# A change to a kernel

A Trainium2 kernel in Tile for eight cores. Each change is traced through the code before it is run; then its result is given, and at the end why.

## The inputs

From the reference program:

~~~python
D_MODEL = 2048
BATCH = 1
SEQ = 256
DEPTH = 1
CHUNK = 64
Q_BLOCK = 128
D_CONV = D_MODEL // 2
CONV_GROUPS = 8
CONV_K = 3
QK_NOPE = 128
QK_ROPE = 64
V_HEAD = 128
MLA_HEADS = (D_MODEL // 2) // V_HEAD
D_ATTN_OUT = MLA_HEADS * V_HEAD
Q_LORA = D_MODEL // 4
KV_LORA = D_MODEL // 4
ROPE_THETA = 10000.0
D_MIX = D_CONV + D_ATTN_OUT
IN_SPLIT_SIZES = (D_CONV, D_CONV, D_CONV, Q_LORA, KV_LORA, QK_ROPE)
IN_COLS = sum(IN_SPLIT_SIZES)
PEER_HEADS = 8
PEER_N_KEYS = 128
PEER_N_EXPERTS = PEER_N_KEYS * PEER_N_KEYS
PEER_QDIM = 256
PEER_TOPK = 16
PEER_TOKEN_BLOCK = 128
N_MOD = 6
EPS = 1e-6
NEG_INF = -1e30
kernel_name = 'hybrid_conv_mla_peer_adaln_block'
_drawn_inputs = setup_float32
def setup_float32(seed: int = 0) -> dict:
    key = jax.random.key(0)
    ks = jax.random.split(key, 20)
    f32 = jnp.float32
    nrm = lambda k, shape, s: jax.random.normal(k, shape, f32) * s
    gain = lambda k, shape: 1.0 + 0.02 * jax.random.normal(k, shape, f32)
    L = DEPTH
    return {
        'x': jax.random.normal(ks[0], (BATCH, SEQ, D_MODEL), f32),
        'c': jax.random.normal(ks[1], (BATCH, D_MODEL), f32),
        'w_ada': nrm(ks[2], (L, D_MODEL, N_MOD * D_MODEL), 0.5 * D_MODEL ** -0.5),
        'b_ada': nrm(ks[3], (L, N_MOD * D_MODEL), 0.02),
        'g_norm_mix': gain(ks[4], (L, D_MODEL)),
        'w_in': nrm(ks[5], (L, D_MODEL, IN_COLS), D_MODEL ** -0.5),
        'conv_w': nrm(ks[6], (L, CONV_K, D_CONV), CONV_K ** -0.5),
        'g_q_lat': gain(ks[7], (L, Q_LORA)),
        'w_uq': nrm(ks[8], (L, Q_LORA, MLA_HEADS * (QK_NOPE + QK_ROPE)), Q_LORA ** -0.5),
        'g_kv_lat': gain(ks[9], (L, KV_LORA)),
        'w_ukv': nrm(ks[10], (L, KV_LORA, MLA_HEADS * (QK_NOPE + V_HEAD)), KV_LORA ** -0.5),
        'g_out_conv': gain(ks[11], (L, D_CONV)),
        'g_out_attn': gain(ks[12], (L, D_ATTN_OUT)),
        'w_out': nrm(ks[13], (L, D_MIX, D_MODEL), D_MIX ** -0.5),
        'g_norm_ffn': gain(ks[14], (L, D_MODEL)),
        'peer_w_q': nrm(ks[15], (L, D_MODEL, PEER_HEADS * PEER_QDIM), D_MODEL ** -0.5),
        'peer_sub_keys': nrm(ks[16], (L, PEER_HEADS, 2, PEER_N_KEYS, PEER_QDIM // 2), (PEER_QDIM // 2) ** -0.5),
        'peer_u': nrm(ks[17], (L, PEER_N_EXPERTS, D_MODEL), D_MODEL ** -0.5),
        'peer_v': nrm(ks[18], (L, PEER_N_EXPERTS, D_MODEL), PEER_HEADS ** -0.5),
        'g_final': gain(ks[19], (D_MODEL,)),
    }
def setup_float32(seed=0):
    import zlib
    import numpy as np
    out = dict(_drawn_inputs(seed))
    spreads = {}
    factors = {'g_norm_mix': 6.227,
     'g_q_lat': 8.0,
     'g_kv_lat': 8.0,
     'g_out_conv': 53.746,
     'g_out_attn': 21.419,
     'g_norm_ffn': 24.758,
     'g_final': 24.733}
    for name, (base, spread) in spreads.items():
        noise = np.random.default_rng([zlib.crc32(name.encode()), seed]).standard_normal(out[name].shape)
        drawn = base * np.exp(spread * noise) if base else spread * noise
        out[name] = __import__('jax').numpy.asarray(drawn.astype(out[name].dtype))
    for name, factor in factors.items():
        out[name] = (out[name] * factor).astype(out[name].dtype)
    return out
def setup_inputs():
    return {k: jnp.asarray(v).astype(jnp.bfloat16) for k, v in setup_float32(0).items()}
~~~

## The kernel

This version passes the check below. Parts that the changes do not touch are left out, as marked.

~~~python
import numpy as np
from concourse import mybir
import concourse.bass as bass
BF = mybir.dt.bfloat16
F32 = mybir.dt.float32
U32 = mybir.dt.uint32
AF = mybir.ActivationFunctionType
ALU = mybir.AluOpType
AX = mybir.AxisListType
ALL = ("core_a", "core_b", "hbm")
GRP = [list(range(8))]
EPS = 1e-6
BIG = 1e30
SETA = "natural_log_exp_and_others"
def input_shard_spec():
    return {
# ... lines 17 to 25 left out
        "peer_sub_keys": (None, ALL, None, None, None),
# ... lines 27 to 29 left out
def _tables():
# ... lines 31 to 33 left out
    rope = np.concatenate([cos, cos, -sin, sin], 0).astype(np.float32)
# ... lines 35 to 51 left out
    return rope, sel, tab, sqt
def kernel(tc, ins, outs):
    nc = tc.nc
    V, S, T, G = nc.vector, nc.scalar, nc.tensor, nc.gpsimd
    out = outs[0]
    def exchange(items, kind, split=False):
        with tc.collective(replica_groups=GRP, shared_outs=[o for o, _, _ in items], sems=len(items) if split else 1) as cc:
            if split:
                incs = [cc.remote_dma_broadcast_einops(o, i, remote_sem=r, **{kind: pat}) for r, (o, i, pat) in zip(cc.sems, items)]
                for r, n, (o, _, _) in zip(cc.sems, incs, items):
                    cc.wait_inc(r, n, acquire=[o])
                return
            (r,) = cc.sems
            tot = 0
            for o, i, pat in items:
                tot += cc.remote_dma_broadcast_einops(o, i, remote_sem=r, **{kind: pat})
            cc.wait_inc(r, tot, acquire=[o for o, _, _ in items])
    rope_np, sel_np, tab_np, sqt_np = _tables()
    rope_d = nc.inline_tensor(rope_np, name="ropetab")
    tab_d = nc.inline_tensor(tab_np, name="tabtab")
    sqt_d = nc.inline_tensor(sqt_np, name="sqttab")
    sel_d = nc.inline_tensor(sel_np, name="seltab")
    pid = nc.sync.partition_id()
    from contextlib import ExitStack
    es = ExitStack()
    psT = es.enter_context(tc.psum_pool(name="psT", bufs=2))
    psA = es.enter_context(tc.psum_pool(name="psA", bufs=5))
    psWcm = tc.psum_pool(name="psW", bufs=1)
    psW = psWcm.__enter__()
    WRM = psW.tile([128, 512], F32, name="WRM")
    tpn = [0]
    psX = []
    def tp():
        tpn[0] += 1
        if psX and tpn[0] % 3 == 0:
            return psX[0].tile([128, 1024], BF, name="tpx", tag="tpx")
        return psT.tile([128, 1024], BF, name="tp", tag="tp")
    def pa():
        return psA.tile([128, 512], F32, name="pa", tag="pa")
    P = es.enter_context(tc.sbuf_pool(name="P", bufs=1, side="left"))
    F2cm = tc.sbuf_pool(name="F2", bufs=1, side="left")
    F2 = F2cm.__enter__()
    F1cm = tc.sbuf_pool(name="F1", bufs=1, side="right")
    F1 = F1cm.__enter__()
    es.enter_context(tc.manual_schedule())
    IOTF = P.tile([128, 128], F32, name="IOTF")
    IOT = P.tile([128, 128], BF, name="IOT")
    GD = P.tile([1, 64], BF, name="GD")
    gate_n = [0]
    def gate(ap):
        n = gate_n[0]
        gate_n[0] += 1
        nc.sync.dma_start(out=GD[0:1, n:n + 1], in_=ap)
    RT1 = P.tile([32, 128], BF, name="RT1")
    S.dma_start(out=RT1[0:16], in_=ins["c"][0].rearrange("(k p) -> k p", p=128))
    S.dma_start(out=RT1[16:32], in_=ins["g_norm_mix"][0].rearrange("(k p) -> k p", p=128))
    X = F1.tile([128, 2, 2048], BF, name="X")
# ... lines 109 to 117 stand in the diff
    load_ada(F2, 0, "adm", 3)
    load_ada(F2, 1, "adm", 3)
    winv = ins["w_in"][0].rearrange("(k p) n -> p k n", p=128)
    WL = F1.tile([128, 16, 128], BF, name="WL")
    nc.sync.dma_start(out=WL[:], in_=winv[:, :, bass.ds(3072 + pid * 128, 128)])
    S.preload_act_table_set(SETA)
    IDF = P.tile([128, 128], F32, name="IDF")
    V.memset(IDF[:], 0.0)
    G.affine_select(out=IDF[:], in_=IDF[:], pattern=[[-1, 128]], compare_op=ALU.not_equal, fill=1.0, base=0, channel_multiplier=1)
    RTB = P.tile([12, 128], BF, name="RTB")
    RT2 = P.tile([32, 128], BF, name="RT2")
    V.memset(RT2[:], 0.0)
    bav = ins["b_ada"][0].rearrange("(a x) -> a x", a=6)
    pidG = nc.gpsimd.partition_id()
    for b in range(2):
        G.dma_start(out=RTB[6 * b:6 * b + 6], in_=bav[:, bass.ds(pidG * 256 + b * 128, 128)])
    G.dma_start(out=RT2[0:2], in_=ins["g_norm_ffn"][0].rearrange("(k p) -> k p", p=128))
    G.dma_start(out=RT2[4:8], in_=ins["g_q_lat"][0].rearrange("(k p) -> k p", p=128))
    G.dma_start(out=RT2[8:12], in_=ins["g_kv_lat"][0].rearrange("(k p) -> k p", p=128))
    G.dma_start(out=RT2[2:4], in_=ins["g_final"][:].rearrange("(k p) -> k p", p=128))
    G.dma_start(out=RT2[12:13], in_=ins["g_out_conv"][:, :])
    G.dma_start(out=RT2[13:14], in_=ins["g_out_attn"][:, :])
    G.dma_start(out=RT2[14:17], in_=ins["conv_w"][0])
    IDB = P.tile([128, 128], BF, name="IDB")
    V.tensor_copy(out=IDB[:], in_=IDF[:])
    ONEF = P.tile([128, 128], F32, name="ONEF")
    V.memset(ONEF[:], 1.0)
    ONEB = P.tile([128, 128], BF, name="ONEB")
    V.memset(ONEB[:], 1.0)
    EPST = P.tile([128, 1], F32, name="EPST")
    V.memset(EPST[:], EPS)
    QM = P.tile([1, 128], BF, name="QM")
    V.memset(QM[:, 0:64], 1.0)
    V.memset(QM[:, 64:128], 0.0)
    KM = P.tile([1, 256], BF, name="KM")
    V.memset(KM[:, 0:192], 0.0)
    V.memset(KM[:, 192:256], -BIG)
    pidV = nc.vector.partition_id()
    def rsqrt(dst, src, tmp, n):
        S.activation(out=tmp, in_=src, func=AF.Ln, scale=1.0 / n, bias=EPST[:src.shape[0], 0:1])
        S.activation(out=dst, in_=tmp, func=AF.Exp, scale=-0.5)
    def warm(n):
        for _ in range(n):
            T.matmul(WRM[:], lhsT=IDB[:], rhs=IDB[:, None, :].to_broadcast([128, 4, 128]), start=True, stop=True)
    tp1 = tp()
    T.transpose(tp1[:, 0:32], RT1[:], IDB[0:32, 0:32])
    VT1 = P.tile([128, 32], F32, name="VT1")
    V.tensor_copy(out=VT1[:], in_=tp1[:, 0:32])
    cc_ = P.tile([128, 16], F32, name="cc_")
    CHL = P.tile([128, 16, 2], BF, name="CHL")
    V.tensor_scalar_max(cc_[:], VT1[:, 0:16], -80.0)
    S.activation(out=cc_[:], in_=cc_[:], func=AF.Exp, scale=-1.0)
    V.tensor_scalar_add(cc_[:], cc_[:], 1.0)
    V.reciprocal(out=cc_[:], in_=cc_[:])
    V.tensor_tensor(out=cc_[:], in0=cc_[:], in1=VT1[:, 0:16], op=ALU.mult)
    V.tensor_copy(out=CHL[:, :, 0], in_=cc_[:])
    V.tensor_tensor(out=CHL[:, :, 1], in0=cc_[:], in1=CHL[:, :, 0], op=ALU.subtract)
    MODL = P.tile([128, 6, 2], F32, name="MODL")
    VTB = P.tile([128, 12], F32, name="VTB")
    def gemv_half(a, ps, hf):
        for b in range(2):
            for k in range(8 * hf, 8 * hf + 8):
                T.matmul(ps[b][:, 0:2], lhsT=AD[a][:, k, b * 128:(b + 1) * 128], rhs=CHL[:, k], start=k == 0, stop=k == 15)
    def mod_fin(a, ps):
        for b in range(2):
            V.tensor_reduce(out=MODL[:, a, b:b + 1], in_=ps[b][:, 0:2], axis=AX.X, op=ALU.add)
        V.tensor_tensor(out=MODL[:, a], in0=MODL[:, a], in1=VTB[:].rearrange("p (b a) -> p a b", b=2)[:, a], op=ALU.add)
    def mod_part(a):
        ps = [pa(), pa()]
        gemv_half(a, ps, 0)
        gemv_half(a, ps, 1)
        mod_fin(a, ps)
    warm(9)
    psm0 = [pa(), pa()]
    gemv_half(0, psm0, 0)
    tp2 = tp()
    T.transpose(tp2[:, 0:12], RTB[:], IDB[0:12, 0:12])
    V.tensor_copy(out=VTB[:], in_=tp2[:, 0:12])
    gemv_half(0, psm0, 1)
    mod_fin(0, psm0)
    psm1 = [pa(), pa()]
    gemv_half(1, psm1, 0)
    gemv_half(1, psm1, 1)
    mod_fin(1, psm1)
    MODG = P.tile([128, 8, 4], F32, name="MODG")
    exchange([(MODG[:], MODL[:, 0:2].rearrange("p a b -> p (a b)"), "R p f -> S p R f")], "repeat")
    gate(MODL[0:1, 1, 0:1].bitcast(BF)[:, 0:1])
    tp3 = tp()
    T.transpose(tp3[:, 0:32], RT2[:], IDB[0:32, 0:32])
    VT2 = P.tile([128, 32], F32, name="VT2")
    V.tensor_copy(out=VT2[:], in_=tp3[:, 0:32])
    GLC = P.tile([128, 1], F32, name="GLC")
    V.tensor_copy(out=GLC[:], in_=VT2[:, bass.ds(pidV + 4, 1)])
    nc.sync.dma_start(out=X[:, 0], in_=xv[:, 0])
    nc.sync.dma_start(out=X[:, 1], in_=xv[:, 1])
    WR = F1.tile([128, 16, 64], BF, name="WR")
    nc.sync.dma_start(out=WR[:], in_=winv[:, :, 4096:4160])
    WUQ = F2.tile([128, 4, 256], BF, name="WUQ")
    WUK = F2.tile([128, 4, 256], BF, name="WUK")
    nc.sync.dma_start(out=WUQ[:, :, 0:192], in_=ins["w_uq"][0].rearrange("(r i) n -> i r n", i=128))
    nc.sync.dma_start(out=WUK[:], in_=ins["w_ukv"][0].rearrange("(r i) n -> i r n", i=128))
    XO = F2.tile([128, 2, 256], BF, name="XO")
    nc.sync.dma_start(out=XO[:], in_=xv[:, :, bass.ds(pid * 256, 256)])
    SEL = P.tile([16, 384], F32, name="SEL")
    nc.sync.dma_start(out=SEL[:], in_=sel_d[:, :])
    ROPE = F2.tile([128, 256], F32, name="ROPE")
    nc.sync.dma_start(out=ROPE[:], in_=rope_d[:, :])
    WC = F1.tile([128, 3, 16, 128], BF, name="WC")
    nc.sync.dma_start(out=WC[:, 1], in_=winv[:, :, bass.ds(1024 + pid * 128, 128)])
    nc.sync.dma_start(out=WC[:, 2], in_=winv[:, :, bass.ds(2048 + pid * 128, 128)])
    XT = F1.tile([128, 16, 2, 128], BF, name="XT")
    A1 = P.tile([128, 8, 2], F32, name="A1")
    A1f = A1[:].rearrange("p r b -> p (r b)")
    SHB = P.tile([128, 16, 2], BF, name="SHB")
    ZH = F1.tile([128, 16, 257], BF, name="ZH")
    WH = F1.tile([128, 16, 128], BF, name="WH")
    WLo = F1.tile([128, 16, 128], BF, name="WLo")
    RH2 = F1.tile([128, 16, 128], BF, name="RH2")
    def x_half(u):
        for hf in range(2):
            t = tp()
            for j in range(8):
                k = hf * 8 + j
                T.transpose(t[:, j * 128:(j + 1) * 128], X[:, u, k * 128:(k + 1) * 128], IDB[:])
            (V.tensor_copy if hf or u else S.copy)(out=XT[:, hf * 8:hf * 8 + 8, u], in_=t[:].rearrange("p (j t) -> p j t", j=8))
    warm(5)
    V.tensor_scalar_add(A1[:], MODG[:, :, 2:4], 1.0)
    V.tensor_tensor(out=A1[:], in0=A1[:], in1=VT1[:, 16:32].rearrange("p (r b) -> p r b", b=2), op=ALU.mult)
    shv = MODG[:, :, 0:2]
    shh = SHB[:, :, 0].rearrange("p (r b) -> p r b", b=2)
    w32s = []
    def w_mult(g):
        ks = slice(4 * g, 4 * g + 4)
        w32 = F1.tile([128, 4, 128], F32, name="w32", bufs=2)
        w32s.append(w32)
        V.tensor_tensor(out=w32[:], in0=WL[:, ks], in1=A1f[:, ks, None].to_broadcast([128, 4, 128]), op=ALU.mult)
        S.copy(out=WH[:, ks], in_=w32[:])
    def w_lo(g, eng):
        ks = slice(4 * g, 4 * g + 4)
        eng.tensor_tensor(out=WLo[:, ks], in0=w32s[g][:], in1=WH[:, ks], op=ALU.subtract)
    for g in range(4):
        w_mult(g)
        if g == 1:
            w_lo(0, V)
            w_lo(1, G)
    V.tensor_copy(out=shh, in_=shv)
    w_lo(2, V)
    w_lo(3, G)
    V.tensor_tensor(out=SHB[:, :, 1].rearrange("p (r b) -> p r b", b=2), in0=shv, in1=shh, op=ALU.subtract)
    V.tensor_copy(out=ZH[:, :, 256].rearrange("p (r b) -> p r b", b=2), in_=shv)
    def zh(g, eng):
        ks = slice(4 * g, 4 * g + 4)
        eng.tensor_tensor(out=ZH[:, ks, 0:256], in0=XT[:, ks].rearrange("p k u t -> p k (u t)"), in1=A1f[:, ks, None].to_broadcast([128, 4, 256]), op=ALU.mult)
    x_half(0)
    SQJ = F1.tile([128, 2048], BF, name="SQJ")
    ss1 = P.tile([128, 2], F32, name="ss1")
    lt2 = P.tile([128, 2], F32, name="lt2")
    S.activation(out=SQJ[:], in_=X[:, 0], func=AF.Square, accum_out=ss1[:, 0:1])
    S.activation(out=SQJ[:], in_=X[:, 1], func=AF.Square, accum_out=ss1[:, 1:2])
    rsqrt(ss1[:], ss1[:], lt2[:], 2048.0)
    warm(6)
    r32 = F1.tile([128, 16, 64], F32, name="r32")
    G.tensor_tensor(out=r32[:], in0=WR[:], in1=A1f[:, :, None].to_broadcast([128, 16, 64]), op=ALU.mult)
    def xk(k):
        return XT[:, k].rearrange("p u t -> p (u t)")
    BC = P.tile([128, 8], F32, name="BC")
    pL = pa()
    pB_ = pa()
    for k in range(16):
        T.matmul(pB_[:, 0:2], lhsT=WL[:, k], rhs=SHB[:, k], start=k == 0, stop=k == 15)
    def lat_mm(u, ks=range(16)):
        for k in ks:
            T.matmul(pL[:, u * 128:(u + 1) * 128], lhsT=WH[:, k], rhs=XT[:, k, u], start=k == 0, stop=False)
            T.matmul(pL[:, u * 128:(u + 1) * 128], lhsT=WLo[:, k], rhs=XT[:, k, u], start=False, stop=k == 15)
    DG = F1.tile([128, 2, 128], F32, name="DG")
    RS = F1.tile([128, 256], F32, name="RS")
    pr = pa()
    x_half(1)
    lat_mm(0)
    V.tensor_reduce(out=BC[:, 0:1], in_=pB_[:, 0:2], axis=AX.X, op=ALU.add)
    V.tensor_tensor(out=BC[:, 5:6], in0=BC[:, 0:1], in1=GLC[:], op=ALU.mult)
    zh(2, V)
    zh(0, G)
    for u in range(2):
        V.tensor_scalar_mul(DG[:, u], IDF[:], ss1[:, u:u + 1])
    zh(3, V)
    lat_mm(1, range(12))
    T.matmul(pr[:, 256:512], lhsT=ONEF[:], rhs=DG[:].rearrange("p u t -> p (u t)"), start=True, stop=True)
    lat_mm(1, range(12, 16))
    S.copy(out=RH2[:, :, 0:64], in_=r32[:])
    G.tensor_tensor(out=RH2[:, :, 64:128], in0=r32[:], in1=RH2[:, :, 0:64], op=ALU.subtract)
    G.tensor_copy(out=WUQ[:, :, 192:224], in_=WUQ[:, :, 160:192])
    G.tensor_copy(out=WUQ[:, :, 224:256], in_=WUQ[:, :, 128:160])
    S.copy(out=RS[:], in_=pr[:, 256:512])
    Lr = F1.tile([128, 256], F32, name="Lr")
    Lg = F1.tile([128, 256], F32, name="Lg")
    sqL = F1.tile([128, 256], F32, name="sqL")
    LT = F2.tile([128, 2, 256], BF, name="LT")
    SQ2 = F1.tile([1, 256], F32, name="SQ2")
    V.tensor_tensor(out=Lr[:], in0=pL[:, 0:256], in1=RS[:], op=ALU.mult)
    S.activation(out=LT[:, 0], in_=Lr[:], func=AF.Identity, scale=GLC[:, 0:1], bias=BC[:, 5:6])
    V.tensor_scalar(out=Lg[:], in0=Lr[:], scalar1=BC[:, 0:1], scalar2=GLC[:, 0:1], op0=ALU.add, op1=ALU.mult)
    S.activation(out=sqL[:], in_=Lr[:], func=AF.Square, bias=BC[:, 0:1])
# ... lines 321 to 356 stand in the diff
        eng.tensor_tensor(out=t1[:], in0=ps[0:64, 0:256], in1=ROPE[0:64], op=ALU.mult)
        eng.tensor_tensor(out=t2[:], in0=ps[64:128, 0:256], in1=ROPE[64:128], op=ALU.mult)
        eng.tensor_tensor(out=t1[:], in0=t1[:], in1=t2[:], op=ALU.add)
        return t1
    MC = F2.tile([128, 256], BF, name="MC")
    MA = F2.tile([128, 256], BF, name="MA")
    cgs = F1.tile([128, 256], F32, name="cgs")
    th = F1.tile([128, 256], F32, name="th")
    Z = F1.tile([128, 258], F32, name="Z")
# ... lines 366 to 376 stand in the diff
        T.matmul(pS[:, 258 + u:259 + u], lhsT=SG[:, u * 128:(u + 1) * 128], rhs=SEL[0:8, 0:1], start=True, stop=True)
    T.matmul(pS[:, 0:256], lhsT=SEL[0:8, 128:256], rhs=SG[:], start=True, stop=True)
    pKn, pQr = pa(), pa()
    for r in range(8):
        T.matmul(pKn[:, 0:256], lhsT=WUK[:, r // 2, 0:128], rhs=LG[:, 4 + r // 2, r % 2], start=r == 0, stop=r == 7)
    for r in range(8):
        T.matmul(pQr[:, 0:256], lhsT=WUQ[:, r // 2, 128:256], rhs=LG[:, r // 2, r % 2], start=r == 0, stop=r == 7)
# ... lines 384 to 423 stand in the diff
    mx = F2.tile([128, 2], F32, name="mx")
# ... lines 425 to 434 stand in the diff
        qs = slice(b * 128, b * 128 + 128)
        ps = pss_[b]
        mm = [(QM[:], KM[:, 256 - nk:256]), (QNH[:, qs], KNH[:, 0:nk]), (QNH[:, qs], KNL[:, 0:nk]),
# ... lines 438 to 445 stand in the diff
        V.scalar_tensor_tensor(out=mx[:, b:b + 1], in0=mx[:, b:b + 1], scalar=-1.0, in1=rqs[:, b:b + 1], op0=ALU.mult, op1=ALU.mult)
# ... lines 447 to 453 stand in the diff
        V.reciprocal(out=sm[:, b:b + 1], in_=sm[:, b:b + 1])
# ... lines 455 to 466 stand in the diff
    V.scalar_tensor_tensor(out=yc[:], in0=Z[:, 2:258], scalar=VT2[:, 16:17], in1=yc[:], op0=ALU.mult, op1=ALU.add)
    def gn_sq(src):
        q = F2.tile([128, 256], BF, name="gsq", bufs=2)
        r_ = F2.tile([128, 256], F32, name="gr", bufs=2)
        S.activation(out=q[:], in_=src, func=AF.Square)
        ps = pa()
        T.matmul(ps[:, 0:256], lhsT=ONEB[:], rhs=q[:], start=True, stop=True)
        rsqrt(r_[:], ps[:, 0:256], r_[:], 128.0)
        return r_
    pO = pa()
# ... lines 477 to 501 stand in the diff
    US, UT = {}, {}
    def u_load(i):
        US[i] = UST.tile([128, 2048], BF, name="us", tag="us")
        for c in range(4):
            nc.sync.dma_start(out=US[i][:, c * 512:(c + 1) * 512], in_=ins["peer_u"][0, i * 128:(i + 1) * 128, c * 512:(c + 1) * 512])
    def u_half(i, hf):
        if hf == 0:
            UT[i] = UV.tile([128, 16, 128], BF, name="ut", tag="uv")
        t = tp()
        for k in range(8):
# ... lines 512 to 535 stand in the diff
            T.matmul(pY[b][:, 0:256], lhsT=WO[:, 8 + r, b * 128:(b + 1) * 128], rhs=MGA[:, r], start=r == 0, stop=False)
# ... lines 537 to 542 stand in the diff
        V.tensor_scalar_mul(YI[:, b, 0:256], XNT[:, b], GF[:, b:b + 1])
    pq = pa()
    for b in range(2):
# ... lines 546 to 587 stand in the diff
    V.tensor_copy(out=KT[:], in_=pk[:, 0:256].rearrange("p (s n) -> p s n", s=2))
    PRE = L.tile([128, 16, 256], BF, name="PRE")
    UB = L.tile([128, 16], F32, name="UB")
    def a_half(i, hf):
        if hf == 0:
            AP[i] = pa()
        ps = AP[i]
        for k in range(8 * hf, 8 * hf + 8):
            T.matmul(ps[:, 0:257], lhsT=UT[i][:, k], rhs=yk(k, 257), start=k == 0, stop=k == 15)
        if hf == 1:
            V.tensor_tensor(out=PRE[:, i], in0=ps[:, 0:256], in1=R2[:], op=ALU.mult)
            V.tensor_copy(out=UB[:, i:i + 1], in_=ps[:, 256:257])
    AP = {}
    u_load(3)
    GT = [L.tile([128, 8, 16, 16], BF, name=f"GT{u}") for u in range(2)]
    S2 = L.tile([128, 2, 2, 128], BF, name="S2")
    v16 = L.tile([128, 2, 2, 16], F32, name="v16")
    LSs = L.tile([128, 2, 3, 16], F32, name="LSs")
    b16 = L.tile([128, 2, 16], F32, name="b16")
    zz = L.tile([128, 2], F32, name="zz")
    eb = L.tile([128, 2, 2, 16], F32, name="eb")
    def topk():
        pSc = pa()
        for u in range(2):
            for s in (1, 0):
                o_ = pSc[:, (u * 2 + s) * 128:(u * 2 + s + 1) * 128]
                T.matmul(o_, lhsT=QH[:, s, u * 128:(u + 1) * 128], rhs=KT[:, s], start=True, stop=False)
                T.matmul(o_, lhsT=QL[:, s, u * 128:(u + 1) * 128], rhs=KT[:, s], start=False, stop=True)
        m8 = L.tile([128, 4, 8], F32, name="m8")
        for i in range(4):
            V.max(out=m8[:, i], in_=pSc[:, i * 128:(i + 1) * 128])
        sc = L.tile([128, 2, 2, 128], F32, name="sc")
        scf = sc[:].rearrange("p u s n -> p (u s) n")
        V.tensor_tensor(out=scf, in0=pSc[:].rearrange("p (i n) -> p i n", i=4), in1=m8[:, :, 0:1].to_broadcast([128, 4, 128]), op=ALU.subtract)
        V.tensor_copy(out=S2[:, :, 0], in_=sc[:, :, 1])
        V.tensor_tensor(out=S2[:, :, 1], in0=sc[:, :, 1], in1=S2[:, :, 0], op=ALU.subtract)
        V.tensor_tensor(out=sc[:, :, 1], in0=S2[:, :, 0], in1=S2[:, :, 1], op=ALU.add)
        sd = L.tile([128, 2, 2, 128], F32, name="sd")
        ix = L.tile([128, 2, 16], U32, name="ix")
        cand = L.tile([128, 2, 16, 16], F32, name="cand")
        cd2 = L.tile([128, 2, 16, 16], F32, name="cd2")
# ... lines 629 to 635 left out
        V.tensor_tensor(out=cand[:], in0=v16[:, :, 0, :, None].to_broadcast([128, 2, 16, 16]), in1=v16[:, :, 1, None, :].to_broadcast([128, 2, 16, 16]), op=ALU.add)
# ... lines 637 to 644 left out
        for u in range(2):
            V.tensor_scalar(out=c2s[u], in0=cus[u], scalar1=b16[:, u, 15:16], scalar2=BIG, op0=ALU.is_lt, op1=ALU.mult)
        V.tensor_tensor(out=cd2[:], in0=cd2[:], in1=v16[:, :, 1, None, :].to_broadcast([128, 2, 16, 16]), op=ALU.add)
        V.tensor_reduce(out=LSs[:, :, 2], in_=cd2[:], axis=AX.X, op=ALU.min)
# ... lines 649 to 651 left out
        V.tensor_copy(out=LSs[:, :, 0], in_=ix[:])
    def gates1():
        S.activation(out=eb[:, :, 0], in_=b16[:], func=AF.Exp)
        S.activation(out=eb[:, :, 1], in_=v16[:, :, 0], func=AF.Exp)
        V.tensor_reduce(out=zz[:], in_=eb[:, :, 0], axis=AX.X, op=ALU.add)
        V.reciprocal(out=zz[:], in_=zz[:])
        V.tensor_tensor(out=LSs[:, :, 1], in0=eb[:, :, 1], in1=zz[:, :, None].to_broadcast([128, 2, 16]), op=ALU.mult)
# ... lines 659 to 661 left out
    G.tensor_copy(out=REP[:], in_=SEL[:, 256:384])
    def lists():
        pl = pa()
# ... lines 665 to 667 left out
        V.tensor_copy(out=LS[:].rearrange("p u s j -> p (u s j)"), in_=pl[0:48, 0:256])
        items = [(RH[8 * hl:8 * hl + 8, u], S2[:, u, hl], "R (S j) n -> S R j n") for u in range(2) for hl in range(2)]
        items += [(LD[q][:], LS[16 * q:16 * q + 16], "R a u S j -> S (R a) u j") for q in range(3)]
        exchange(items, "rearrange")
    GSt, Gst = {}, {}
    def g_a(qq):
        u, q = divmod(qq, 4)
        if q == 0:
            GSt[u] = L.tile([128, 8, 16, 16], BF, name="GS", bufs=2)
        j0 = q * 4
        pe2 = pa()
        T.matmul(pe2[:], lhsT=REP[:], rhs=RH[:, u, j0:j0 + 4].rearrange("p j n -> p (j n)"), start=True, stop=True)
        e2 = L.tile([128, 4, 128], BF, name="e2", bufs=2)
        S.activation(out=e2[:], in_=pe2[:].rearrange("p (j n) -> p j n", j=4), func=AF.Exp)
        Rm = L.tile([128, 4, 128], BF, name="Rm", bufs=2)
        P1 = L.tile([128, 4, 128], BF, name="P1", bufs=2)
        for j in range(4):
            V.tensor_scalar(out=P1[:, j], in0=IOT[:], scalar1=LD[0][:, u, j0 + j:j0 + j + 1], scalar2=LD[1][:, u, j0 + j:j0 + j + 1], op0=ALU.is_equal, op1=ALU.mult)
        for j in range(4):
            V.scalar_tensor_tensor(out=Rm[:, j], in0=pe2[:, j * 128:(j + 1) * 128], scalar=LD[2][:, u, j0 + j:j0 + j + 1], in1=e2[:, j], op0=ALU.is_ge, op1=ALU.mult)
        Gst[qq] = (Rm, P1)
    def g_b(qq):
# ... lines 690 to 692 left out
        pgm = pa()
        for j in range(4):
            T.matmul(pgm[:, j * 128:(j + 1) * 128], lhsT=Rm[:, j], rhs=P1[:, j], start=True, stop=True)
        S.copy(out=GSv[:, :, 4 * q:4 * q + 4].rearrange("p i t -> p t i"), in_=pgm[:].rearrange("p (t i) -> p t i", t=4))
        if q == 3:
            exchange([(GT[u][:], GSt[u][:], "R p S a t -> S p R a t")], "rearrange")
    VTl = {}
    def v_load(n):
        q, g = divmod(n, 4)
        VTl[n] = UV.tile([128, 4, 512], BF, name="vt", tag="uv")
        for c in range(4):
            r0 = g * 512 + c * 128
            nc.sync.dma_start(out=VTl[n][:, c], in_=ins["peer_v"][0, r0:r0 + 128, q * 512:(q + 1) * 512])
# ... lines 706 to 709 left out
    def last_prep1():
        XN = L.tile([128, 2, 256], F32, name="XN", tag="qt")
        px = pa()
# ... lines 713 to 715 left out
        S.copy(out=XN[:], in_=px[:].rearrange("p (u d) -> p u d", u=2))
        exchange([(XNF0[:], XN[:], "R (S j) u d -> S (R j) u d")], "rearrange")
    def last_prep1b():
# ... lines 719 to 722 left out
        G.tensor_copy(out=W2[:], in_=TAB[:, 128:264])
    GAl = []
    def last_prep2():
        GC = L.tile([128, 4], F32, name="GC")
        V.tensor_copy(out=GC[:, 0:2], in_=MODL[:, 5])
        V.tensor_copy(out=GC[:, 2:4], in_=VT2[:, 2:4])
        pc_ = pa()
        T.transpose(pc_[0:4, 0:128], GC[:], IDF[:])
        GCT = L.tile([4, 128], F32, name="GCT")
        V.tensor_copy(out=GCT[:], in_=pc_[0:4, 0:128])
        GA = L.tile([32, 128], F32, name="GA")
        GAl.append(GA)
        exchange([(GA[:], GCT[:], "R q p -> S (R q) p")], "repeat")
    def last_prep3():
        GA = GAl[0]
        pg = pa()
        for q in range(4):
            T.matmul(pg[:, q * 128:(q + 1) * 128], lhsT=SQT[:, q * 128:(q + 1) * 128], rhs=GA[:], start=True, stop=True)
        V.tensor_copy(out=GB[:], in_=pg[:])
    hooks = {}
    def at(unit, fn, *a):
        hooks.setdefault(unit, []).append((fn, a))
# ... lines 745 to 753 left out
    at(24, mod_part, 5)
# ... lines 755 to 758 left out
    def gelu(i):
        S.activation(out=PRE[:, i], in_=PRE[:, i], func=AF.Gelu, bias=UB[:, i:i + 1])
    def g_mult(u, i):
        av = PRE[:, i, u * 128:(u + 1) * 128].rearrange("p (r j) -> p r j", r=8)
        V.tensor_tensor(out=av, in0=av, in1=GT[u][:, :, i], op=ALU.mult)
# ... lines 764 to 769 left out
    for i in range(16):
        if i + 1 < 16:
            u_half(i + 1, 0)
        run(2 * i)
        a_half(i, 0)
        if i + 1 < 16:
            u_half(i + 1, 1)
            if i + 4 < 16:
                u_load(i + 4)
        a_half(i, 1)
        run(2 * i + 1)
        if i == 4:
            load_ada(L, 5, "ad5", 1)
# ... lines 783 to 789 left out
    psX.clear()
    psF = [tp()[:].bitcast(F32), tp()[:].bitcast(F32)]
    RPs = {}
    def v_mm(u, q, ps, ks, cols=slice(0, 512)):
        for i in ks:
            T.matmul(ps[:, cols], lhsT=PRE[:, i, u * 128:(u + 1) * 128], rhs=VTl[q * 4 + i // 4][:, i % 4, cols], start=i == 0, stop=i == 15)
    def v_out(u, q, ps, eng):
        PO = L.tile([128, 512], BF, name="PO", bufs=2)
        (S.copy if eng is S else V.tensor_copy)(out=PO[:], in_=ps[:])
        RPs[u, q] = L.tile([128, 512], BF, name="RP", bufs=4)
        exchange([(RPs[u, q][:], PO[:], "R (S j) n -> S (R j) n")], "rearrange")
    def v_chunk(u, q, eng):
        ps = pa()
        v_mm(u, q, ps, range(16))
        v_out(u, q, ps, eng)
    def v_sum(u, q):
        for hf in range(2):
            s = 2 * q + hf
            T.matmul(psF[u][:, 0:256], lhsT=W2[:, 7 - s:135 - s], rhs=RPs[u, q][:, hf * 256:(hf + 1) * 256], start=s == 0, stop=s == 7)
    fst = {}
    def fin_1(u):
        fo = L.tile([128, 256], F32, name="fo", bufs=2)
        fj = L.tile([128, 256], F32, name="fj")
        ss = L.tile([128, 2], F32, name="ss", bufs=2)
        fst[u] = (fo, ss)
        V.tensor_tensor(out=fo[:], in0=psF[u][:, 0:256], in1=GB[:, 0:256], op=ALU.mult)
        V.tensor_tensor(out=fo[:], in0=fo[:], in1=XNF[:, u], op=ALU.add)
        S.activation(out=fj[:], in_=fo[:], func=AF.Square, accum_out=ss[:, 0:1])
        V.tensor_tensor(out=fo[:], in0=fo[:], in1=GB[:, 256:512], op=ALU.mult)
    def fin_2(u):
        fo, ss = fst[u]
        FO = L.tile([128, 256], BF, name="FO", bufs=2)
        ps = pa()
        T.matmul(ps[:, 0:1], lhsT=TAB[:, 0:128], rhs=ss[:, 0:1], start=True, stop=True)
        rsqrt(ss[:, 1:2], ps[:, 0:1], ss[:, 1:2], 1.0)
        V.tensor_scalar_mul(FO[:], fo[:], ss[:, 1:2])
        FG = L.tile([128, 8, 256], BF, name="FG")
        exchange([(FG[:], FO[:], "R p f -> S p R f")], "repeat")
# ... lines 828 to 843 left out
    ps12 = pa()
# ... lines 845 to 854 left out
    es.close()
~~~

## The check

Each version is built for the chip and then run in the instruction-level simulator with its race detector on. The run must end, and the outputs must be finite and agree with the reference within bounds. A version can fail by a data race, a semaphore race, a deadlock, NaN or inf, wrong values, a read of memory that it has not written, or a refusal by the build. The simulator fills memory that was never written with NaN and refuses most reads of bytes that still belong to an earlier tile. Tile gives a tile its slot at its first write; tiles of one tag take their slots in the order in which the code first writes them, while other ready work may be reordered; a deadlock over slots is found when the kernel is built.

## Change 1, to the kernel above

~~~diff
--- before.py
+++ after.py
@@ -109,9 +109,10 @@
     xv = ins["x"][0].rearrange("(u p) d -> p u d", p=128)
     adav = ins["w_ada"][0].rearrange("(k p) n -> p k n", p=128)
     AD = {}
-    def load_ada(pool, a, tag, bufs=2):
-        AD[a] = pool.tile([128, 16, 256], BF, name=f"ad{a}", tag=tag, bufs=bufs)
-        for hf in range(2):
+    def load_ada(pool, a, tag, bufs=2, hfs=(0, 1)):
+        if a not in AD:
+            AD[a] = pool.tile([128, 16, 256], BF, name=f"ad{a}", tag=tag, bufs=bufs)
+        for hf in hfs:
             nc.sync.dma_start(
                 out=AD[a][:, 8 * hf:8 * hf + 8],
                 in_=adav[:, 8 * hf:8 * hf + 8, bass.ds(a * 2048 + pid * 256, 256)])
@@ -321,36 +322,38 @@
     V.tensor_tensor(out=LT[:, 1], in0=Lg[:], in1=LT[:, 0], op=ALU.subtract)
     for k in range(4, 8):
         S.activation(out=ZH[:, k, 0:256], in_=xk(k), func=AF.Identity, scale=A1f[:, k:k + 1])
-    warm(5)
-    pss = pa()
-    T.matmul(pss[0:1, 0:256], lhsT=ONEF[:, 0:1], rhs=sqL[:], start=True, stop=True)
-    V.tensor_copy(out=SQ2[:], in_=pss[0:1, 0:256])
-    def conv_mm(j, p_):
-        for k in range(16):
+    def conv_mm(j, p_, ks=range(16)):
+        for k in ks:
             T.matmul(p_[:, 0:257], lhsT=WC[:, j, k], rhs=ZH[:, k, 0:257], start=k == 0, stop=k == 15)
     pR = pa()
     pRb = pa()
     for k in range(16):
         T.matmul(pRb[0:64, 0:2], lhsT=WR[:, k], rhs=SHB[:, k], start=k == 0, stop=k == 15)
-    for k in range(16):
-        T.matmul(pR[:, 0:256], lhsT=RH2[:, k], rhs=xk(k), start=k == 0, stop=k == 15)
+    for k in range(8):
+        T.matmul(pR[:, 0:256], lhsT=RH2[:, k], rhs=xk(k), start=k == 0, stop=False)
+    pss = pa()
+    T.matmul(pss[0:1, 0:256], lhsT=ONEF[:, 0:1], rhs=sqL[:], start=True, stop=True)
+    V.tensor_copy(out=SQ2[:], in_=pss[0:1, 0:256])
+    for k in range(8, 16):
+        T.matmul(pR[:, 0:256], lhsT=RH2[:, k], rhs=xk(k), start=False, stop=k == 15)
+    pC = pa()
+    conv_mm(1, pC)
     LG = F2.tile([128, 8, 2, 256], BF, name="LG")
     SG = F2.tile([8, 256], F32, name="SG")
     exchange([(LG[:], LT[:], "R p a t -> S p R a t"), (SG[:], SQ2[:], "R p t -> S (R p) t")], "repeat")
     gate(SQ2[0:1, 0:1].bitcast(BF)[:, 0:1])
     nc.sync.dma_start(out=WC[:, 0], in_=winv[:, :, bass.ds(pid * 128, 128)])
-    load_ada(F2, 2, "adm", 3)
-    load_ada(F2, 4, "adm", 3)
     WO = F2.tile([128, 16, 256], BF, name="WO")
     wov = ins["w_out"][0].rearrange("(k p) n -> p k n", p=128)
     nc.sync.dma_start(out=WO[:, 8:16], in_=wov[:, 8:16])
+    nc.sync.dma_start(out=WO[:, 0:8], in_=wov[:, 0:8])
+    load_ada(F2, 2, "adm", 3)
+    load_ada(F2, 4, "adm", 3, (0,))
     WQ = P.tile([128, 16, 256], BF, name="WQ")
     wqv = ins["peer_w_q"][0].rearrange("(k p) n -> p k n", p=128)
     def wq_load(*cs):
         for c in cs:
             nc.sync.dma_start(out=WQ[:, 4 * c:4 * c + 4], in_=wqv[:, 4 * c:4 * c + 4])
-    nc.sync.dma_start(out=WO[:, 0:8], in_=wov[:, 0:8])
-    wq_load(0, 1)
     def rope(ps, eng=V):
         t1 = F2.tile([64, 256], F32, name="rp1", bufs=2)
         t2 = F2.tile([64, 256], F32, name="rp2", bufs=2)
@@ -366,11 +369,23 @@
     yc = F1.tile([128, 256], F32, name="yc")
     krs = F1.tile([128, 256], F32, name="krs")
     krl_ = F1.tile([64, 256], F32, name="krl_")
+    KA = F2.tile([128, 256], BF, name="KA")
+    KB = F2.tile([128, 256], BF, name="KB")
+    G.memset(Z[:, 0:2], 0.0)
     V.tensor_reduce(out=BC[0:64, 4:5], in_=pRb[0:64, 0:2], axis=AX.X, op=ALU.add)
     S.copy(out=krl_[:], in_=pR[64:128, 0:256])
     V.tensor_tensor(out=krs[0:64], in0=pR[0:64, 0:256], in1=krl_[:], op=ALU.add)
     V.tensor_tensor(out=krs[0:64], in0=krs[0:64], in1=RS[0:64], op=ALU.mult)
     V.tensor_scalar_add(krs[0:64], krs[0:64], BC[0:64, 4:5])
+    S.copy(out=krs[96:128], in_=krs[0:32])
+    V.tensor_copy(out=krs[64:96], in_=krs[32:64])
+    krf = rope(krs)
+    S.copy(out=KA[0:64], in_=krf[:])
+    V.tensor_copy(out=BC[:, 1:2], in_=pC[:, 256:257])
+    V.tensor_tensor(out=cgs[:], in0=pC[:, 0:256], in1=RS[:], op=ALU.mult)
+    V.tensor_tensor(out=KA[64:128], in0=krf[:], in1=KA[0:64], op=ALU.subtract)
+    S.copy(out=KB[64:128], in_=KA[0:64])
+    S.copy(out=KB[0:64], in_=KA[64:128])
     pS = pa()
     for u in range(2):
         T.matmul(pS[:, 256 + u:257 + u], lhsT=SG[:, u * 128:(u + 1) * 128], rhs=SEL[0:8, 128:129], start=True, stop=True)
@@ -384,40 +399,28 @@
     pQn = pa()
     for r in range(8):
         T.matmul(pQn[:, 0:256], lhsT=WUQ[:, r // 2, 0:128], rhs=LG[:, r // 2, r % 2], start=r == 0, stop=r == 7)
-    pC = pa()
-    conv_mm(1, pC)
+    pH = pa()
+    conv_mm(2, pH)
     RB = F2.tile([128, 260], F32, name="RB")
     knf = F2.tile([128, 256], F32, name="knf")
     QNH = F2.tile([128, 256], BF, name="QNH")
     QNL = F2.tile([128, 256], BF, name="QNL")
     KNH = F2.tile([128, 256], BF, name="KNH")
     KNL = F2.tile([128, 256], BF, name="KNL")
-    KA = F2.tile([128, 256], BF, name="KA")
-    KB = F2.tile([128, 256], BF, name="KB")
     QA = F2.tile([128, 256], BF, name="QA")
     SCL = float(192.0 ** -0.5)
     rqs = F2.tile([128, 2], F32, name="rqs")
-    S.activation(out=RB[:], in_=pS[:, 0:260], func=AF.Ln, scale=1.0 / 512.0, bias=EPST[:])
-    S.copy(out=krs[96:128], in_=krs[0:32])
-    S.activation(out=RB[:], in_=RB[:], func=AF.Exp, scale=-0.5)
-    G.tensor_copy(out=krs[64:96], in_=krs[32:64])
-    krf = rope(krs, G)
+    rsqrt(RB[:], pS[:, 0:260], RB[:], 512.0)
+    S.activation(out=cgs[:], in_=cgs[:], func=AF.Identity, bias=BC[:, 1:2])
     V.tensor_tensor(out=knf[:], in0=pKn[:, 0:256], in1=RB[:, 0:256], op=ALU.mult)
     S.copy(out=KNH[:], in_=knf[:])
     qrf = rope(pQr)
     V.tensor_tensor(out=KNL[:], in0=knf[:], in1=KNH[:], op=ALU.subtract)
-    S.copy(out=KA[0:64], in_=krf[:])
     S.copy(out=QA[0:64], in_=qrf[:])
-    G.tensor_tensor(out=KA[64:128], in0=krf[:], in1=KA[0:64], op=ALU.subtract)
     S.copy(out=QNH[:], in_=pQn[:, 0:256])
     V.tensor_tensor(out=QA[64:128], in0=qrf[:], in1=QA[0:64], op=ALU.subtract)
     V.tensor_tensor(out=QNL[:], in0=pQn[:, 0:256], in1=QNH[:], op=ALU.subtract)
     V.tensor_scalar_mul(rqs[:], RB[:, 258:260], SCL)
-    S.copy(out=KB[64:128], in_=KA[0:64])
-    G.tensor_copy(out=KB[0:64], in_=KA[64:128])
-    G.memset(Z[:, 0:2], 0.0)
-    V.tensor_copy(out=BC[:, 1:2], in_=pC[:, 256:257])
-    V.tensor_tensor(out=cgs[:], in0=pC[:, 0:256], in1=RS[:], op=ALU.mult)
     VS = F2.tile([128, 2, 128], BF, name="VS")
     PT0 = F2.tile([128, 256], BF, name="PT0")
     PT1 = F2.tile([128, 128], BF, name="PT1")
@@ -425,10 +428,6 @@
     sm = F2.tile([128, 2], F32, name="sm")
     pe = F2.tile([128, 2, 256], F32, name="pe")
     pb = F2.tile([128, 2, 256], BF, name="pb")
-    pV = pa()
-    for u in range(2):
-        for r in range(8):
-            T.matmul(pV[:, u * 128:(u + 1) * 128], lhsT=LG[:, 4 + r // 2, r % 2, u * 128:(u + 1) * 128], rhs=WUK[:, r // 2, 128:256], start=r == 0, stop=r == 7)
     pss_ = [pa(), pa()]
     for b in (1, 0):
         nk = 128 * (b + 1)
@@ -438,8 +437,12 @@
               (QA[:, qs], KA[:, 0:nk]), (QA[:, qs], KB[:, 0:nk]), (QNL[:, qs], KNH[:, 0:nk])]
         for n, (q_, k_) in enumerate(mm):
             T.matmul(ps[:, 0:nk], lhsT=q_, rhs=k_, start=n == 0, stop=n == len(mm) - 1)
-    pH = pa()
-    conv_mm(2, pH)
+    pV = pa()
+    for u in range(2):
+        for r in range(8):
+            T.matmul(pV[:, u * 128:(u + 1) * 128], lhsT=LG[:, 4 + r // 2, r % 2, u * 128:(u + 1) * 128], rhs=WUK[:, r // 2, 128:256], start=r == 0, stop=r == 7)
+    V.tensor_copy(out=BC[:, 2:3], in_=pH[:, 256:257])
+    V.tensor_tensor(out=th[:], in0=pH[:, 0:256], in1=RS[:], op=ALU.mult)
     for b in (1, 0):
         nk = 128 * (b + 1)
         V.reduce_max(out=mx[:, b:b + 1], in_=pss_[b][:, 0:nk], axis=AX.X)
@@ -447,7 +450,8 @@
         S.activation(out=pe[:, b, 0:nk], in_=pss_[b][:, 0:nk], func=AF.Exp, scale=rqs[:, b:b + 1], bias=mx[:, b:b + 1], accum_out=sm[:, b:b + 1])
     for u in range(2):
         S.activation(out=VS[:, u], in_=pV[:, u * 128:(u + 1) * 128], func=AF.Identity, scale=RB[:, 256 + u:257 + u])
-    S.activation(out=cgs[:], in_=cgs[:], func=AF.Identity, bias=BC[:, 1:2])
+    pB = pa()
+    conv_mm(0, pB, range(4))
     tpp = tp()
     for b in (1, 0):
         nk = 128 * (b + 1)
@@ -455,12 +459,9 @@
         V.tensor_scalar_mul(pb[:, b, 0:nk], pe[:, b, 0:nk], sm[:, b:b + 1])
         for kk in range(b + 1):
             T.transpose(tpp[:, (b + kk) * 128:(b + kk + 1) * 128], pb[:, b, kk * 128:(kk + 1) * 128], IDB[:])
-    pB = pa()
-    conv_mm(0, pB)
+    conv_mm(0, pB, range(4, 10))
     S.copy(out=PT0[:], in_=tpp[:, 0:256])
-    S.copy(out=PT1[:], in_=tpp[:, 256:384])
-    V.tensor_copy(out=BC[:, 2:3], in_=pH[:, 256:257])
-    V.tensor_tensor(out=th[:], in0=pH[:, 0:256], in1=RS[:], op=ALU.mult)
+    V.tensor_copy(out=PT1[:], in_=tpp[:, 256:384])
     V.scalar_tensor_tensor(out=Z[:, 2:258], in0=th[:], scalar=BC[:, 2:3], in1=cgs[:], op0=ALU.add, op1=ALU.mult)
     V.tensor_scalar_mul(yc[:], Z[:, 0:256], VT2[:, 14:15])
     V.scalar_tensor_tensor(out=yc[:], in0=Z[:, 1:257], scalar=VT2[:, 15:16], in1=yc[:], op0=ALU.mult, op1=ALU.add)
@@ -477,25 +478,24 @@
     T.matmul(pO[:, 0:128], lhsT=VS[:, 0], rhs=PT0[:, 0:128], start=True, stop=True)
     T.matmul(pO[:, 128:256], lhsT=VS[:, 0], rhs=PT0[:, 128:256], start=True, stop=False)
     T.matmul(pO[:, 128:256], lhsT=VS[:, 1], rhs=PT1[:], start=False, stop=True)
+    conv_mm(0, pB, range(10, 16))
+    r_a = gn_sq(pO[:, 0:256])
     V.tensor_copy(out=BC[:, 3:4], in_=pB[:, 256:257])
     V.tensor_tensor(out=th[:], in0=pB[:, 0:256], in1=RS[:], op=ALU.mult)
+    V.scalar_tensor_tensor(out=MA[:], in0=pO[:, 0:256], scalar=VT2[:, 13:14], in1=r_a[:], op0=ALU.mult, op1=ALU.mult)
     V.scalar_tensor_tensor(out=yc[:], in0=th[:], scalar=BC[:, 3:4], in1=yc[:], op0=ALU.add, op1=ALU.mult)
-    r_a = gn_sq(pO[:, 0:256])
-    mod_part(2)
-    V.scalar_tensor_tensor(out=MA[:], in0=pO[:, 0:256], scalar=VT2[:, 13:14], in1=r_a[:], op0=ALU.mult, op1=ALU.mult)
-    warm(4)
+    warm(2)
     r_c = gn_sq(yc[:])
     V.scalar_tensor_tensor(out=MC[:], in0=yc[:], scalar=VT2[:, 12:13], in1=r_c[:], op0=ALU.mult, op1=ALU.mult)
+    mod_part(2)
     MGA = F2.tile([128, 8, 256], BF, name="MGA")
     MGC = F2.tile([128, 8, 256], BF, name="MGC")
     exchange([(MGA[:], MA[:], "R p t -> S p R t"), (MGC[:], MC[:], "R p t -> S p R t")], "repeat", split=True)
     gate(MA[0:1, 0:1])
-    wq_load(2)
     gate(MC[0:1, 0:1])
-    load_ada(F2, 3, "adm", 3)
-    wq_load(3)
+    load_ada(F2, 4, "adm", 3, (1,))
+    wq_load(0, 1, 2)
     SK = P.tile([128, 2, 128], BF, name="SK")
-    nc.sync.dma_start(out=SK[:], in_=ins["peer_sub_keys"][0, 0].rearrange("s n d -> n s d"))
     F1cm.__exit__(None, None, None)
     UV = es.enter_context(tc.sbuf_pool(name="UV", bufs=18, side="right", reuse_waits="tile"))
     UST = es.enter_context(tc.sbuf_pool(name="UST", bufs=3, side="right", reuse_waits="tile"))
@@ -512,24 +512,22 @@
             kk = hf * 8 + k
             T.transpose(t[:, k * 128:(k + 1) * 128], US[i][:, kk * 128:(kk + 1) * 128], IDB[:])
         S.copy(out=UT[i][:, hf * 8:hf * 8 + 8], in_=t[:].rearrange("p (k e) -> p k e", k=8))
-    u_load(0)
     xt_ = tp()
     for b in range(2):
         for u in range(2):
             T.transpose(xt_[:, b * 256 + u * 128:b * 256 + u * 128 + 128], XO[:, u, b * 128:(b + 1) * 128], IDB[:])
     XTO = P.tile([128, 2, 256], BF, name="XTO")
     V.tensor_copy(out=XTO[:], in_=xt_[:, 0:512].rearrange("p (b t) -> p b t", b=2))
-    mod_part(4)
     GF = P.tile([128, 2], F32, name="GF")
-    V.tensor_scalar_add(GF[:], MODL[:, 4], 1.0)
-    V.tensor_tensor(out=GF[:], in0=GF[:], in1=VT2[:, 0:2], op=ALU.mult)
+    psm4 = [pa(), pa()]
+    gemv_half(4, psm4, 0)
     YI = P.tile([128, 2, 256], BF, name="YI")
     YG = P.tile([128, 8, 2, 258], BF, name="YG")
     XNT = P.tile([128, 2, 256], F32, name="XNT")
     sqx = P.tile([128, 2, 256], BF, name="sqx")
     SQ3 = P.tile([1, 256], F32, name="SQ3")
     SG3 = P.tile([8, 256], F32, name="SG3")
-    warm(10)
+    warm(6)
     pY = [pa(), pa()]
     for b in range(2):
         for r in range(8):
@@ -537,6 +535,10 @@
     for b in range(2):
         for r in range(8):
             T.matmul(pY[b][:, 0:256], lhsT=WO[:, r, b * 128:(b + 1) * 128], rhs=MGC[:, r], start=False, stop=r == 7)
+    gemv_half(4, psm4, 1)
+    mod_fin(4, psm4)
+    V.tensor_scalar_add(GF[:], MODL[:, 4], 1.0)
+    V.tensor_tensor(out=GF[:], in0=GF[:], in1=VT2[:, 0:2], op=ALU.mult)
     for b in range(2):
         V.scalar_tensor_tensor(out=XNT[:, b], in0=pY[b][:, 0:256], scalar=MODL[:, 2, b:b + 1], in1=XTO[:, b], op0=ALU.mult, op1=ALU.add)
         S.activation(out=sqx[:, b], in_=XNT[:, b], func=AF.Square)
@@ -546,42 +548,53 @@
         T.matmul(pq[0:1, 0:256], lhsT=ONEB[:, 0:1], rhs=sqx[:, b], start=b == 0, stop=b == 1)
     V.tensor_copy(out=SQ3[:], in_=pq[0:1, 0:256])
     SHG = P.tile([128, 8, 2], F32, name="SHG")
+    exchange([(YG[:, :, :, 0:256], YI[:], "R p b t -> S p R b t"), (SG3[:], SQ3[:], "R p t -> S (R p) t")], "repeat", split=True)
+    gate(SQ3[0:1, 0:1].bitcast(BF)[:, 0:1])
+    wq_load(3)
+    load_ada(F2, 3, "adm", 3)
+    nc.sync.dma_start(out=SK[:], in_=ins["peer_sub_keys"][0, 0].rearrange("s n d -> n s d"))
+    u_load(0)
+    G.iota(IOTF[:], pattern=[[1, 128]], base=0, channel_multiplier=0, allow_small_or_imprecise_dtypes=True)
+    G.tensor_copy(out=IOT[:], in_=IOTF[:])
+    warm(8)
+    def yk(k, n=256):
+        return YG[:, k // 2, k % 2, 0:n]
+    pr2 = pa()
+    pqs = [pa(), pa()]
+    T.matmul(pr2[:, 0:256], lhsT=ONEF[0:8, :], rhs=SG3[:], start=True, stop=True)
+    for s in range(2):
+        for k in range(16):
+            T.matmul(pqs[s][:, 0:256], lhsT=WQ[:, k, s * 128:(s + 1) * 128], rhs=yk(k), start=k == 0, stop=k == 15)
     mod_part(3)
-    exchange([(YG[:, :, :, 0:256], YI[:], "R p b t -> S p R b t"), (SG3[:], SQ3[:], "R p t -> S (R p) t"), (SHG[:], MODL[:, 3], "R p f -> S p R f")], "repeat", split=True)
-    gate(SQ3[0:1, 0:1].bitcast(BF)[:, 0:1])
+    exchange([(SHG[:], MODL[:, 3], "R p f -> S p R f")], "repeat")
+    gate(MODL[0:1, 3, 0:1].bitcast(BF)[:, 0:1])
     u_load(1)
     u_load(2)
-    G.iota(IOTF[:], pattern=[[1, 128]], base=0, channel_multiplier=0, allow_small_or_imprecise_dtypes=True)
-    G.tensor_copy(out=IOT[:], in_=IOTF[:])
     F2cm.__exit__(None, None, None)
     L = es.enter_context(tc.sbuf_pool(name="L", bufs=1, side="left", reuse_waits="tile"))
-    u_half(0, 0)
-    u_half(0, 1)
-    warm(9)
-    psWcm.__exit__(None, None, None)
-    psX.append(es.enter_context(tc.psum_pool(name="psX", bufs=1)))
     TAB = L.tile([128, 264], F32, name="TAB")
     SQT = L.tile([32, 512], F32, name="SQT")
     KT = L.tile([128, 2, 128], BF, name="KT")
     R2 = L.tile([128, 256], F32, name="R2")
-    pr2 = pa()
-    T.matmul(pr2[:, 0:256], lhsT=ONEF[0:8, :], rhs=SG3[:], start=True, stop=True)
-    rsqrt(R2[:], pr2[:, 0:256], R2[:], 2048.0)
     qt = L.tile([128, 2, 256], F32, name="qt", tag="qt")
-    pqs = [pa(), pa()]
-    def yk(k, n=256):
-        return YG[:, k // 2, k % 2, 0:n]
     QH = L.tile([128, 2, 256], BF, name="QH")
     QL = L.tile([128, 2, 256], BF, name="QL")
     qb = L.tile([128, 4], F32, name="qb")
+    rsqrt(R2[:], pr2[:, 0:256], R2[:], 2048.0)
+    for s in range(2):
+        V.tensor_tensor(out=qt[:, s], in0=pqs[s][:, 0:256], in1=R2[:], op=ALU.mult)
+    pqb = pa()
+    u_half(0, 0)
+    u_half(0, 1)
     V.tensor_copy(out=YG[:, :, :, 256], in_=SHG[:])
     for s in range(2):
         for k in range(16):
-            T.matmul(pqs[s][:, 0:257], lhsT=WQ[:, k, s * 128:(s + 1) * 128], rhs=yk(k, 257), start=k == 0, stop=k == 15)
-        V.tensor_copy(out=qb[:, s:s + 1], in_=pqs[s][:, 256:257])
-        V.tensor_tensor(out=qt[:, s], in0=pqs[s][:, 0:256], in1=R2[:], op=ALU.mult)
+            T.matmul(pqb[:, s:s + 1], lhsT=WQ[:, k, s * 128:(s + 1) * 128], rhs=YG[:, k // 2, k % 2, 256:257], start=k == 0, stop=k == 15)
+        V.tensor_copy(out=qb[:, s:s + 1], in_=pqb[:, s:s + 1])
         S.activation(out=QH[:, s], in_=qt[:, s], func=AF.Identity, bias=qb[:, s:s + 1])
         V.scalar_tensor_tensor(out=QL[:, s], in0=qt[:, s], scalar=qb[:, s:s + 1], in1=QH[:, s], op0=ALU.add, op1=ALU.subtract)
+    psWcm.__exit__(None, None, None)
+    psX.append(es.enter_context(tc.psum_pool(name="psX", bufs=1)))
     pk = tp()
     for s in range(2):
         T.transpose(pk[:, s * 128:(s + 1) * 128], SK[:, s], IDB[:])
~~~

### Trace

1. Inventory, in diff order.
 - `load_ada` gains `hfs` and an `if a not in AD` guard (tag `adm`, 3 slots).
 - `conv_mm` gains `ks`. `pss` moves into the middle of the `pR` sum, and `conv_mm(1, pC)` moves before the LT/SQ2 exchange. The WO, ADA and WQ loads are reordered.
 - KA/KB are declared earlier, and the `krs`, `rope`, `KA`, `KB`, `cgs` work moves before `pS`. `conv_mm(2, pH)` takes the old place of `pC`. `rsqrt` replaces the two RB activations.
 - `pV` moves after the scores, and `th` moves before the softmax.
 - `pB` is summed in k ranges 0–3, 4–9, 10–15. PT1 moves to Vector.
 - `gn_sq(pO)` comes before `yc`; `mod_part(2)` comes after MC.
 - AD4 half 1 and WQ 0–2 load behind `gate(MC...)`. `psm4` is split around `pY`.
 - SHG leaves the YG/SG3 exchange and gets its own. `pqs` narrows to 256 columns, and a new `pqb` holds the bias. The psW exit moves later.

2. Ada halves. Does the second call for a=4 make a second tile? `if a not in AD:` skips it, so `hfs=(1,)` writes `AD[4][:, 8:16]` of the same tile. First writes under `adm` run AD0, AD1, AD2, AD4, AD3. AD4 needs one of the first tiles back, and AD3 another. AD0 and AD1 have their last reads in `gemv_half(0, psm0, 1)` and `gemv_half(1, psm1, 1)`, before the first exchange. Three slots suffice. AD4's halves are read by `gemv_half(4, psm4, 0)` and `(…, 1)`, both after both loads.

3. Sync-queue cycle? `gate(MC[0:1, 0:1])` waits for MC, which needs conv and VT2, but no AD4 or WQ. AD4 half 1 and WQ 0–2 follow it. `gate(SQ3...)` needs XNT, from `pY`, MODL[:, 2] and XTO. MODL[:, 2] uses AD2, issued after the SQ2 gate and before the MA gate; neither MA nor MC reads AD2. WQ part 3, AD3, SK and `u_load(0)` follow the SQ3 gate, and nothing feeding SQ3 reads them. The gate on MODL[0:1, 3] waits for `mod_part(3)`, whose AD3 was loaded ahead of that gate. `mod_part(3)` stands behind `pqs` on Tensor, and `pqs` needs WQ 0–3, also ahead. `u_load(1)` and `u_load(2)` come after; `u_half(0)` needs only `u_load(0)`. No cycle.

4. PSUM slots, first half; psA has five. pL, pB_, pr are live, then pRb and pR fill five. `pss` needs one back: pL is released by `Lr` and `sqL` follows from it, pB_ by the BC reduce, pr by the RS copy. None waits for pss. `pC` takes another. The pR group has start at k=0 of `range(8)` and `start=False` for 8–15. Does pss's start clear pR's bits? The Trainium skill's PSUM page limits the clear to the bank of the output, and pss is another tile in another bank, as is WRM. The sum holds.

5. Next slots: pS, pKn, pQr, pQn, pH. pss is freed by SQ2, pR and pRb by the krs lines, pC by `BC[:, 1:2]` and `cgs`, all earlier in Vector or Scalar order. The five then fill psA. `pss_[1]` and `pss_[0]` need two back: pS goes after RB Ln, pKn after knf, pQr after qrf, pQn after QNL. These precede the score operands and do not read scores. pH is read by `th` on Vector after QNL and rqs, and `conv_mm(2, pH)` is ahead of the scores on Tensor. pV, then pB: live are pss_ 2, pV, pB, perhaps pH, at most five. pO and gn's tile need returns by the Exp reads and the VS copies. PT0/PT1 come from Exp, and VS from pV; neither needs pO. `mod_part(2)` takes two after MA has consumed pO and `th` has consumed pB. Closed.

6. The krs chain. `S.copy(krs[96:128])` and `V.tensor_copy(krs[64:96])` fill the upper half before `rope(krs)`, so all 128 rows are written. On Vector the rope inputs pair partitions 0 with 0 and 64 with 64. The Vector page warns of two SBUF inputs in different quadrants: `krf[:]` and `KA[0:64]` both start at 0, with the output at 64. KA[0:64] is Scalar's, KA[64:128] Vector's, and KB copies both after. All are written before the scores. `rp1`/`rp2` have two buffers for krf and qrf.

7. Does `conv_mm(1, pC)` read unwritten ZH? k 0–3 are `zh(0, G)`, 4–7 the Scalar loop, 8–11 and 12–15 `zh(2/3, V)`, and column 256 was copied before. WC[:, 1] was loaded. `cgs` and Z are declared before their earlier writes: the lines `cgs =` and `Z =` precede the new block. `cgs` bias reads `BC[:, 1:2]`, written by Vector above it. `rsqrt(RB, pS[:, 0:260], RB, 512.0)` is the same scale, bias and exponent, and pS columns 0–259 are all written.

8. Split pB. k=0 starts, k=15 stops, and 4+6+6 covers 0–15. Transposes to tpp and the pO groups between them use other banks, so no bits of pB are cleared. The first Z line reads `th` before the second `th` overwrites it, by Vector order with tracked dependencies. PT0 on Scalar and PT1 on Vector read one bank; does that collide? Tile serializes two engines on one bank within a tensor.

9. Middle PSUM. psm4 two, pY two, pq is the fifth. `gemv_half(4, psm4, 1)` keeps `start=k==0` false for k 8–15 and stops at 15; pY starts in other banks. MODL[:, 4] precedes GF, and the printed YI multiply follows GF. MODL[:, 2] comes from `mod_part(2)`, earlier.

10. Last PSUM. pr2, pqs 2 and mod_part(3)'s 2 make five; earlier tiles pY, psm4 and pq are freed by XNT, mod_fin and SQ3. `pqb` needs one: pr2 goes at the Ln of R2, pqs at the `qt` multiplies, the ada pair at mod_fin. None waits for pqb. R2 lies in L, which may overlie F2 tiles; the last F2 readers (AD3 in `mod_part(3)`) stand earlier on Tensor. No cycle.

11. `pqb[:, s:s+1]`: a one-column bf16 moving operand `YG[..., 256:257]`, written by `V.tensor_copy(out=YG[:, :, :, 256], in_=SHG[:])` before. The s=1 start clears bits of column 0, but that group is complete and its data stays; its Vector read is ordered against Tensor by bank. `pqs` times R2 plus `qb` gives the former result. The wide `yk(k, 257)` in `a_half` also follows that copy.

12. Exchanges. The split one now has two items and two sems, zipped in step; `acquire=[o]` covers YG and SG3. The SHG one uses one sem and one item, like GA's. MODL[:, 3] is finished before it. Its bytes no longer precede readers by the old exchange, so who acquires SHG? `cc.wait_inc(r, tot, acquire=[...])`, before the YG column copy.

13. psW exit and `warm`. The last printed warm is `warm(8)`, before the exit; 2+5+1 banks remain. `tp()` is called as often before the psX append as in the old order (u_half 0 twice, xt_), so `pk` comes after it with the same count. `u_load(0..2)` fit three `us` slots, and `u_load(3)` follows `u_half(0)`. P and F2 keep the same tiles and sizes.

14. Weighing: no fault found. The riskiest new access is the late bias path, SHG to YG column 256 to pqb, closed by the wait of the new exchange and the Vector copy before the matmuls. The five-slot fill at mod_part(3) is next, closed by the R2 and qt reads. The forecast is a pass.

Verdict before the run: it passes the check (chance of passing: 88 in 100).

### Result

The version produced NaN or inf.

~~~text
concourse.bass_interp.WorkerFailure: Worker process crashed during simulation: 3 (exit code 1)
Worker 3 raised bass_rust.NonfiniteError: MODL_181 has 1 nan elements, 100%
~~~

## Why change 1 failed

Another version passed the same check. Against the failing version:

~~~diff
--- before.py
+++ after.py
@@ -98,10 +98,11 @@
     IOT = P.tile([128, 128], BF, name="IOT")
     GD = P.tile([1, 64], BF, name="GD")
     gate_n = [0]
-    def gate(ap):
+    GDF = P.tile([1, 64], F32, name="GDF")
+    def gate(ap, f32=False):
         n = gate_n[0]
         gate_n[0] += 1
-        nc.sync.dma_start(out=GD[0:1, n:n + 1], in_=ap)
+        nc.sync.dma_start(out=(GDF if f32 else GD)[0:1, n:n + 1], in_=ap)
     RT1 = P.tile([32, 128], BF, name="RT1")
     S.dma_start(out=RT1[0:16], in_=ins["c"][0].rearrange("(k p) -> k p", p=128))
     S.dma_start(out=RT1[16:32], in_=ins["g_norm_mix"][0].rearrange("(k p) -> k p", p=128))
@@ -202,7 +203,7 @@
     mod_fin(1, psm1)
     MODG = P.tile([128, 8, 4], F32, name="MODG")
     exchange([(MODG[:], MODL[:, 0:2].rearrange("p a b -> p (a b)"), "R p f -> S p R f")], "repeat")
-    gate(MODL[0:1, 1, 0:1].bitcast(BF)[:, 0:1])
+    gate(MODL[0:1, 1, 0:1], True)
     tp3 = tp()
     T.transpose(tp3[:, 0:32], RT2[:], IDB[0:32, 0:32])
     VT2 = P.tile([128, 32], F32, name="VT2")
@@ -341,7 +342,7 @@
     LG = F2.tile([128, 8, 2, 256], BF, name="LG")
     SG = F2.tile([8, 256], F32, name="SG")
     exchange([(LG[:], LT[:], "R p a t -> S p R a t"), (SG[:], SQ2[:], "R p t -> S (R p) t")], "repeat")
-    gate(SQ2[0:1, 0:1].bitcast(BF)[:, 0:1])
+    gate(SQ2[0:1, 0:1], True)
     nc.sync.dma_start(out=WC[:, 0], in_=winv[:, :, bass.ds(pid * 128, 128)])
     WO = F2.tile([128, 16, 256], BF, name="WO")
     wov = ins["w_out"][0].rearrange("(k p) n -> p k n", p=128)
@@ -549,7 +550,7 @@
     V.tensor_copy(out=SQ3[:], in_=pq[0:1, 0:256])
     SHG = P.tile([128, 8, 2], F32, name="SHG")
     exchange([(YG[:, :, :, 0:256], YI[:], "R p b t -> S p R b t"), (SG3[:], SQ3[:], "R p t -> S (R p) t")], "repeat", split=True)
-    gate(SQ3[0:1, 0:1].bitcast(BF)[:, 0:1])
+    gate(SQ3[0:1, 0:1], True)
     wq_load(3)
     load_ada(F2, 3, "adm", 3)
     nc.sync.dma_start(out=SK[:], in_=ins["peer_sub_keys"][0, 0].rearrange("s n d -> n s d"))
@@ -567,7 +568,7 @@
             T.matmul(pqs[s][:, 0:256], lhsT=WQ[:, k, s * 128:(s + 1) * 128], rhs=yk(k), start=k == 0, stop=k == 15)
     mod_part(3)
     exchange([(SHG[:], MODL[:, 3], "R p f -> S p R f")], "repeat")
-    gate(MODL[0:1, 3, 0:1].bitcast(BF)[:, 0:1])
+    gate(MODL[0:1, 3, 0:1], True)
     u_load(1)
     u_load(2)
     F2cm.__exit__(None, None, None)
~~~

The added `gate(MODL[0:1, 3, 0:1].bitcast(BF)[:, 0:1])` is the read that fails. `MODL` is F32, so the bf16 view has two elements per value, and `[:, 0:1]` takes one half of one word. The message's "1 nan elements, 100%" means the whole read was one element, as in this DMA. The half must be the low one. The upper half of a finite float32 keeps its exponent and could not be NaN. The low half holds arbitrary mantissa bits. As bf16 it is NaN when eight of them are all ones and the seven beneath are not all zero: 254 of 65536 patterns, about 1 in 256 per core if the bits are random. On worker 3 the value of slot 3 evidently hit one. The message does not name the slot; slot 1's identical gate stood in the passing kernel, whose low halves were evidently not NaN on any core, and the change leaves its arithmetic alone.

The rule comes from the message: the simulator rejects a non-finite element in an operand that a DMA like this one reads.

The repair gives `gate` an F32 target, `GDF`, and passes `MODL[0:1, 3, 0:1], True`, so the finite float is read whole. The three older gates on F32 words are changed in the same way, and no other line differs. It cures the mistyped read and does not silence the check.

On a chip only the checker objects: the copy moves two bytes between same-dtype operands, and the printed code only ever writes `GD`.

The trace in hindsight. Step 3 treated each gate only as an ordering point: "The gate on MODL[0:1, 3] waits for `mod_part(3)`". It did not look at the bytes that the gate copies. Step 12 went over the new exchange and skipped the gate right after it. No step asked what a bf16 view of an F32 word contains. Step 14's "no fault found" was therefore false, and the risks it ranked, the late bias path and the five-slot fill, left the new gate out.

The printed lines showed the risk: `MODL = P.tile([128, 6, 2], F32, ...)`, the `.bitcast(BF)[:, 0:1]`, and a check that rejects NaN. Two gates on `SQ2` and `SQ3` and one on `MODL` slot 1 already had that form. Each was a draw that happened to come out finite. The change adds another, on a value not gated before. The actual low bits on the eight cores could not be read off the code, so the trace could have named a chance of about 3 percent over eight cores for the new draw, not a certainty. The failing run stopped here and says nothing of the remaining steps, but the repaired version, which differs in the gates alone, passed, so the rest of the change held no other fault that this check sees.

To carry over. When a change adds a dummy copy used only for ordering, check the dtype it views: one bf16 half of an F32 word is arbitrary bits and can read as NaN to a checker that rejects non-finite operands.
